# A change to a kernel

A Trainium2 kernel in Tile. Each change is traced through the code before it is run; then its result is given, and at the end why.

## The inputs

From the reference program:

~~~python
D_MODEL = 1024
BATCH = 1
SEQ = 2048
DEPTH = 1
CHUNK = 64
D_MIX = 2 * D_MODEL
D_MLSTM = D_MIX // 2
D_CONV = D_MIX - D_MLSTM
N_HEADS = 4
HEAD_DIM = D_MLSTM // N_HEADS
CONV_WIDTH = 31
D_IN_PROJ = 5 * D_MLSTM + 2 * N_HEADS + 3 * D_CONV
EPS = 1e-6
M_INIT = -1e30
kernel_name = "hybrid_mlstm_conformer_conv_block"
_first_inputs = setup_inputs
_narrow_inputs = setup_inputs
_drawn_inputs = setup_inputs
def setup_inputs(seed: int = 0) -> dict:
    key = jax.random.key(seed)
    ks = jax.random.split(key, 12)
    f32 = jnp.float32
    x = jax.random.normal(ks[0], (BATCH, SEQ, D_MODEL), f32)
    norm_g = 1.0 + 0.02 * jax.random.normal(ks[1], (DEPTH, D_MODEL), f32)
    w_in = jax.random.normal(ks[2], (DEPTH, D_MODEL, D_IN_PROJ), f32) * D_MODEL ** -0.5
    i_bias = 0.1 * jax.random.normal(ks[3], (DEPTH, N_HEADS), f32)
    f_bias = (jnp.linspace(3.0, 6.0, N_HEADS, dtype=f32)[None, :]
              + 0.1 * jax.random.normal(ks[4], (DEPTH, N_HEADS), f32))
    b_gates = jnp.concatenate([i_bias, f_bias], axis=-1)
    mh_norm_g = 1.0 + 0.02 * jax.random.normal(ks[5], (DEPTH, D_MLSTM), f32)
    conv_w = jax.random.normal(ks[6], (DEPTH, CONV_WIDTH, D_CONV), f32) * CONV_WIDTH ** -0.5
    conv_b = 0.02 * jax.random.normal(ks[7], (DEPTH, D_CONV), f32)
    conv_ln_g = 1.0 + 0.02 * jax.random.normal(ks[8], (DEPTH, D_CONV), f32)
    conv_ln_b = 0.02 * jax.random.normal(ks[9], (DEPTH, D_CONV), f32)
    w_out = jax.random.normal(ks[10], (DEPTH, D_MIX, D_MODEL), f32) * D_MIX ** -0.5
    final_norm_g = 1.0 + 0.02 * jax.random.normal(ks[11], (D_MODEL,), f32)
    return {"x": x, "norm_g": norm_g, "w_in": w_in, "b_gates": b_gates,
            "mh_norm_g": mh_norm_g, "conv_w": conv_w, "conv_b": conv_b,
            "conv_ln_g": conv_ln_g, "conv_ln_b": conv_ln_b, "w_out": w_out,
            "final_norm_g": final_norm_g}
def setup_inputs(seed=0):
    import zlib
    import numpy as np
    out = dict(_first_inputs(seed))
    spreads = {}
    factors = {'norm_g': 2.764,
     'mh_norm_g': 7.209,
     'conv_b': 6.48,
     'conv_ln_g': 8.0,
     'conv_ln_b': 8.0,
     'final_norm_g': 2.828}
    for name, (base, spread) in spreads.items():
        noise = np.random.default_rng([zlib.crc32(name.encode()), seed]).standard_normal(out[name].shape)
        drawn = base * np.exp(spread * noise) if base else spread * noise
        out[name] = __import__('jax').numpy.asarray(drawn.astype(out[name].dtype))
    for name, factor in factors.items():
        out[name] = (out[name] * factor).astype(out[name].dtype)
    return out
def setup_inputs(seed=0):
    out = dict(_narrow_inputs(seed))
    wider = {'mh_norm_g': 3.92, 'conv_ln_g': 5.44, 'conv_ln_b': 5.17, 'final_norm_g': 3.18}
    for name, times in wider.items():
        mean = out[name].mean()
        out[name] = (mean + times * (out[name] - mean)).astype(out[name].dtype)
    return out
def setup_inputs(seed=0):
    import zlib
    import numpy as np
    out = dict(_drawn_inputs(seed))
    spreads = {}
    factors = {}
    for name, (base, spread) in spreads.items():
        noise = np.random.default_rng([zlib.crc32(name.encode()), seed]).standard_normal(out[name].shape)
        drawn = base * np.exp(spread * noise) if base else spread * noise
        out[name] = __import__('jax').numpy.asarray(drawn.astype(out[name].dtype))
    for name, factor in factors.items():
        out[name] = (out[name] * factor).astype(out[name].dtype)
    return out
~~~

## The kernel

This version passes the check below.

~~~python
from collections import deque
from contextlib import ExitStack
import concourse.bass as bass
import concourse.tile as tile
from concourse import mybir
from concourse.bass import ds, ts
from concourse.masks import (
    make_identity,
    make_lower_triangular,
    make_upper_triangular,
)
from concourse._compat import with_exitstack
F32 = mybir.dt.float32
F32R = mybir.dt.float32r
AF = mybir.ActivationFunctionType
ALU = mybir.AluOpType
P = 128
D = 1024
SEQ = 2048
HT = 1024
NH = 4
HD = 256
L = 128
NCH = HT // L
NB = 8
CW = 31
EPS = 1e-6
BIG = 1e30
VW = HD + 2
V_NG, V_CB, V_LG, V_LB, V_MG, V_CW = 0, 8, 16, 24, 32, 40
NVEC = 40 + NB * CW
@with_exitstack
def hybrid_block_kernel(
    ctx: ExitStack,
    tc: tile.TileContext,
    x: bass.AP,
    xT: bass.AP,
    wu: bass.AP,
    wv0: bass.AP,
    wo: bass.AP,
    vecs: bass.AP,
    bg: bass.AP,
    fg: bass.AP,
    out: bass.AP,
):
    nc = tc.nc
    HP = 2000
    PUMP = 0.5
    WARM = 14
    PAD, ODD = 8, 48
    def pool(name, bufs, **kw):
        return ctx.enter_context(tc.tile_pool(name=name, bufs=bufs, **kw))
    cp = pool("cp", 1)
    up = pool("up", 8)
    wp = pool("wp", 4)
    rp = pool("rp", 2)
    k4p = pool("k4p", 7)
    ozp = pool("ozp", 4)
    vp = pool("vp", 4)
    cvp = pool("cvp", 2)
    yp = pool("yp", 1)
    nmp = pool("nmp", 2)
    k2p = pool("k2p", 4)
    mlp = pool("mlp", 2)
    sp = pool("sp", 2)
    gp = pool("gp", 1)
    gm = pool("gm", 5, space=bass.MemoryType.PSUM)
    tp = pool("tp", 1, space=bass.MemoryType.PSUM)
    acc = pool("acc", 2, space=bass.MemoryType.PSUM)
    dr = pool("dr", 1, space=bass.MemoryType.DRAM)
    ones = cp.tile([P, P], F32, name="ones")
    nc.gpsimd.memset(ones, 1.0)
    vec = cp.tile([P, NVEC], F32, name="vec")
    with tc.high_priority(offset=2 * HP):
        nc.scalar.dma_start(vec[:, :V_CW], vecs[:, :V_CW])
    wu_ = sp.tile([P, 1], F32, name="warm", bufs=1)
    nc.scalar.activation(wu_, ones[:, 0:1], AF.Sigmoid)
    wps = acc.tile([P, 512], F32, tag="acc", name="warm_ps")
    for i in range(WARM):
        nc.tensor.matmul(wps[:, :P], ones, ones, start=True, stop=True)
    ident = cp.tile([P, P], F32, name="ident")
    make_identity(nc, ident)
    invd = cp.tile([P, 1], F32, name="invd")
    nc.gpsimd.memset(invd, 1.0 / D)
    tri = cp.tile([P, P], F32, name="tri")
    make_upper_triangular(nc, tri, val=1.0, diag=True)
    maskb = cp.tile([P, P], F32, name="maskb")
    make_lower_triangular(nc, maskb, val=BIG, diag=False)
    nhalf = cp.tile([P, 8], F32, name="nhalf")
    nc.gpsimd.memset(nhalf, -0.5)
    epsc = cp.tile([P, 1], F32, name="epsc")
    nc.gpsimd.memset(epsc, EPS)
    econst = cp.tile([P, NCH], F32, name="econst")
    nc.gpsimd.memset(econst, 2.718281828459045)
    nc.sync.dma_start(vec[:, V_CW:], vecs[:, V_CW:])
    bgt = cp.tile([P, 8], F32, name="bgt")
    nc.sync.dma_start(bgt, bg[0].partition_broadcast(P))
    halo = cp.tile([P, NB, CW - 1], F32, name="halo")
    cp.tile([P, PAD], F32, name="pad")
    nc.gpsimd.memset(halo, 0.0)
    def col(base, i):
        return vec[:, base + i : base + i + 1]
    ysc = [dr.tile([P, NB, HT], F32, name=f"ysc{h}") for h in range(2)]
    zsc = [dr.tile([P, NB, HT], F32, name=f"zsc{h}") for h in range(2)]
    csc = [dr.tile([P, 2, VW], F32, name=f"csc{h}") for h in range(NH)]
    nsc = [dr.tile([NH, HT], F32, name=f"nsc{h}") for h in range(2)]
    mixs = [dr.tile([P, 16, 512], F32, name=f"mixs{b}") for b in range(4)]
    bgq = deque()
    credit = [0.0]
    def push(cost, fn):
        bgq.append((cost, fn))
    hold = [0]
    pin = [False]
    def in_turn(ins):
        if pin[0]:
            tc.keep_in_program_order(ins)
            pin[0] = False
    def pump(us):
        credit[0] += us
        if hold[0] > 0:
            hold[0] -= 1
            credit[0] = min(credit[0], 25.0)
            return
        while bgq and credit[0] > 0:
            cost, fn = bgq.popleft()
            fn()
            credit[0] -= cost
        if not bgq:
            credit[0] = min(credit[0], 0.0)
    def drain():
        while bgq:
            bgq.popleft()[1]()
        credit[0] = 0.0
    mlq = deque()
    gq = []
    def gate_step(everything=False):
        while gq:
            if gq[0][0] > 0 and not everything:
                gq[0][0] -= 1
                return
            try:
                gq[0][0] = next(gq[0][1]) - 1
            except StopIteration:
                gq.clear()
            if not everything:
                return
    def ml_slot():
        gate_step()
        if mlq:
            for fn in mlq.popleft():
                fn()
    def ml_drain():
        while mlq:
            ml_slot()
    def first_hand():
        return tc.high_priority(offset=HP)
    wsrc = []
    wtile = {}
    wstate = {"raw": 0, "prep": 0}
    raws = {}
    def w_load(j):
        ap, n, _ = wsrc[j]
        r = rp.tile([P, 1056], F32, tag="raw", name=f"wr{j}")
        raws[j] = (r, n)
        if j > 0:
            with first_hand():
                nc.sync.dma_start(r[:, : 2 * n], ap)
    def w_first(half):
        r, n = raws[0]
        with first_hand():
            (nc.sync if half else nc.scalar).dma_start(
                r[:, half * n : (half + 1) * n], wsrc[0][0][:, 2 * half : 2 * half + 2, :]
            )
    def w_prep(i):
        with first_hand():
            w_prep_(i)
    def w_prep_(i):
        r, n = raws[i // 2]
        odd = wsrc[i // 2][2]
        s = r[:, (i % 2) * n : (i % 2 + 1) * n]
        both = wp.tile([P, 1152], F32R, tag="w", name=f"w{i}")
        o2 = 576 if n == 528 else odd + 512
        hi, lo = both[:, odd : odd + n], both[:, o2 : o2 + n]
        nc.scalar.copy(hi, s)
        nc.gpsimd.tensor_tensor(out=lo, in0=s, in1=hi.bitcast(F32), op=ALU.subtract)
        wtile[i] = (hi, lo)
    WAHEAD = 3
    def w_advance(i):
        while wstate["prep"] <= min(i + WAHEAD, 2 * len(wsrc) - 1):
            k = wstate["prep"]
            while wstate["raw"] <= min(k // 2 + 1, len(wsrc) - 1):
                w_load(wstate["raw"])
                wstate["raw"] += 1
            w_prep(k)
            wstate["prep"] += 1
    uh, ul = {}, {}
    rstd = {}
    sums = {}
    def u_rstd(hf):
        sm = sums[hf]
        rs = sp.tile([P, NCH], F32, tag="rs8", name=f"rs_{hf}")
        rb = cp.tile([P, HT], F32, tag="rb", name=f"rb_{hf}")
        for g in range(2):
            ps = acc.tile([P, 512], F32, tag="acc", name=f"us_{hf}_{g}")
            for i in range(4):
                o = g * 512 + i * P
                nc.tensor.matmul(ps[:, i : i + 1], sm[:, o : o + P], invd, start=True, stop=True)
            rg = rs[:, 4 * g : 4 * g + 4]
            nc.vector.tensor_scalar(out=rg, in0=ps[:, 0:4], scalar1=EPS, scalar2=None, op0=ALU.add)
            nc.gpsimd.tensor_tensor(out=rg, in0=rg, in1=nhalf[:, 0:4], op=ALU.pow)
            bc = bcast_cols(rg, 4, f"u{hf}_{g}")
            nc.scalar.copy(rb[:, g * 512 : (g + 1) * 512], bc[:, :512])
        rstd["c"], rstd["b"] = rs, rb
    def bcast_cols(cols, n, nm):
        ps = acc.tile([P, 512], F32, tag="acc", name=f"bc_{nm}")
        dg = k2p.tile([P, 4, P], F32, tag="k2", name=f"dg_{nm}")
        nc.vector.tensor_tensor(
            out=dg[:, :n], in0=ident.unsqueeze(1).broadcast_to([P, n, P]),
            in1=cols.unsqueeze(2).broadcast_to([P, n, P]), op=ALU.mult,
        )
        nc.tensor.matmul(ps[:, : n * P], ones, dg[:, :n].rearrange("p a b -> p (a b)"), start=True, stop=True)
        return ps
    def utiles(key):
        both = up.tile([P, 2048], F32R, tag="u", name=f"u_{key[0]}_{key[1]}")
        h_, l_ = both[:, :1024], both[:, 1024:]
        uh[key], ul[key] = h_, l_
        return h_, l_
    def split(key, src):
        h_, l_ = utiles(key)
        nc.scalar.copy(h_, src)
        nc.vector.tensor_tensor(out=l_, in0=src, in1=h_.bitcast(F32), op=ALU.subtract)
    def u_kc(hf, kc, parts=1):
        with first_hand():
            r = k4p.tile([P, HT], F32, tag="k4", name=f"xr_{hf}_{kc}")
            h_, l_ = utiles((f"u{hf}", kc))
            n = HT // parts
            for i in range(parts):
                nc.sync.dma_start(r[:, i * n : (i + 1) * n], xT[hf, kc][:, i * n : (i + 1) * n])
            for i in range(parts):
                sl = slice(i * n, (i + 1) * n)
                nc.scalar.activation(h_[:, sl], r[:, sl], AF.Identity, scale=col(V_NG, kc))
                nc.vector.scalar_tensor_tensor(
                    out=l_[:, sl], in0=r[:, sl], scalar=col(V_NG, kc), in1=h_[:, sl].bitcast(F32),
                    op0=ALU.mult, op1=ALU.subtract,
                )
        if kc == 0:
            sums[hf] = ozp.tile([P, HT], F32, tag="oz", name=f"sm_{hf}")
            nc.scalar.activation(sums[hf], r, AF.Square)
        else:
            nc.scalar.activation(r, r, AF.Square)
            nc.vector.tensor_tensor(out=sums[hf], in0=sums[hf], in1=r, op=ALU.add)
    mraw = {}
    def m_load(b, kp):
        r = cvp.tile([P, 1024], F32, tag="c", name=f"mr_{b}_{kp}")
        nc.sync.dma_start(r.rearrange("p (a t) -> p a t", a=2), mixs[b][:, 2 * kp : 2 * kp + 2, :])
        mraw[b, kp] = r
    def m_kc(b, kp):
        with first_hand():
            for j in range(kp, min(kp + 2, 8)):
                if (b, j) not in mraw:
                    m_load(b, j)
            split((f"m{b}", kp), mraw[b, kp])
    wpos = [0]
    def unit(kind, nk, kpt, ncol, opnd, evac, step_us=2.6, hook=None, toks=None, ntail=0):
        ps = [gm.tile([P, 512], F32, tag="gm", name=f"gm_{wpos[0]}_{i}") for i in range(4)]
        base = wpos[0]
        def products(kc, i):
            wh, wl = wtile[base + kc // kpt]
            o = (kc % kpt) * ncol
            ah, al = opnd(kc)
            first, last = kc == 0, kc == nk - 1
            for pi, (wt, at) in enumerate(((wh, ah), (wh, al), (wl, ah))):
                st, sp_ = first and pi == 0, last and pi == 2
                if kind == "fm":
                    cb, tb = i % 2, i // 2
                    nc.tensor.matmul(
                        ps[i], wt[:, o + cb * P : o + (cb + 1) * P], at[:, tb * 512 : (tb + 1) * 512],
                        start=st, stop=sp_,
                    )
                elif kind == "tm2":
                    for t2 in range(2):
                        t = 2 * i + t2
                        nc.tensor.matmul(
                            ps[i][:, t2 * 256 : (t2 + 1) * 256], at[:, t * P : (t + 1) * P],
                            wt[:, o : o + ncol],
                            start=st and t2 == 0, stop=sp_, skip_group_check=True,
                        )
                else:
                    t = toks[i]
                    nc.tensor.matmul(
                        ps[i][:, :ncol], at[:, t * P : (t + 1) * P], wt[:, o : o + ncol],
                        start=st, stop=sp_,
                    )
        tail = nk - ntail
        for kc in range(tail):
            w_advance(base + kc // kpt)
            if hook is not None:
                hook(kc)
            for i in range(4):
                products(kc, i)
            ml_slot()
            pump(step_us * PUMP)
        for kc in range(tail, nk):
            w_advance(base + kc // kpt)
        wpos[0] += nk // kpt
        for i in range(4):
            for kc in range(tail, nk):
                products(kc, i)
            if hook is not None:
                for kc in range(tail + i * ntail // 4, tail + (i + 1) * ntail // 4):
                    hook(kc)
            with first_hand():
                evac(i, ps[i])
            for _ in range(ntail // 4):
                ml_slot()
                pump(step_us * PUMP)
    q_t, k_t, v_t, oz_t = {}, {}, {}, {}
    gate = {}
    def ev_q(hf, h):
        def f(i, ps):
            cb, tb = i % 2, i // 2
            if cb == 0:
                q_t[h, tb] = k4p.tile([P, 2, 512], F32, tag="k4", name=f"q_{hf}_{h}_{tb}")
            nc.scalar.copy(q_t[h, tb][:, cb, :], ps)
        return f
    def ev_k(hf, h):
        def f(i, ps):
            cb, tb = i % 2, i // 2
            if cb == 0:
                k_t[h, tb] = k4p.tile([P, 2, 512], F32, tag="k4", name=f"k_{hf}_{h}_{tb}")
            nc.scalar.activation(k_t[h, tb][:, cb, :], ps, AF.Identity, scale=HD ** -0.5)
        return f
    def v_alloc(hf, h, i):
        v_t[h, i] = vp.tile([P, 2, 2, VW], F32R, tag="v", name=f"v_{hf}_{h}_{i}")
        vf = v_t[h, i].bitcast(F32)
        nc.gpsimd.memset(vf[:, :, :, HD:VW], 0.0)
        nc.gpsimd.memset(vf[:, 0, :, HD : HD + 1], 1.0)
    def v_split(v, j, ps, rc):
        nc.scalar.activation(v[:, 0, j, :HD], ps, AF.Identity, scale=rc)
        nc.vector.scalar_tensor_tensor(
            out=v[:, 1, j, :HD], in0=ps, scalar=rc, in1=v[:, 0, j, :HD].bitcast(F32),
            op0=ALU.mult, op1=ALU.subtract,
        )
    def ev_v(hf, h):
        def f(i, ps):
            v_alloc(hf, h, i)
            for j in range(2):
                v_split(
                    v_t[h, i], j, ps[:, j * HD : (j + 1) * HD], rstd["c"][:, 2 * i + j : 2 * i + j + 1]
                )
        return f
    def ev_v0(hf, g, gt):
        def f(i, ps):
            t = 4 * g + i
            if t % 2 == 0:
                v_alloc(hf, 0, t // 2)
            rc = rstd["c"][:, t : t + 1]
            v_split(v_t[0, t // 2], t % 2, ps[:, :HD], rc)
            nc.vector.scalar_tensor_tensor(
                out=gt[:, t, :], in0=ps[:, HD : HD + 8], scalar=rc, in1=bgt, op0=ALU.mult, op1=ALU.add
            )
        return f
    def ev_o(hf, h):
        def f(i, ps):
            oz_t[h, i] = ozp.tile([P, 2, 2, HD], F32, tag="oz", name=f"oz_{hf}_{h}_{i}")
            for j in range(2):
                nc.scalar.activation(
                    oz_t[h, i][:, 0, j], ps[:, j * HD : (j + 1) * HD], AF.Sigmoid,
                    scale=rstd["c"][:, 2 * i + j : 2 * i + j + 1],
                )
        return f
    def ev_z(hf, h):
        def f(i, ps):
            t = oz_t[h, i]
            for j in range(2):
                pv = ps[:, j * HD : (j + 1) * HD]
                rc = rstd["c"][:, 2 * i + j : 2 * i + j + 1]
                nc.scalar.activation(t[:, 1, j], pv, AF.Sigmoid, scale=rc)
                nc.vector.scalar_tensor_tensor(
                    out=t[:, 1, j], in0=pv, scalar=rc, in1=t[:, 1, j], op0=ALU.mult, op1=ALU.mult
                )
        return f
    def gates(hf, gt):
        n = NH * NCH
        def t32(nm, bufs=None):
            return gp.tile([P, NH, NCH], F32, name=f"{nm}{hf}", tag=nm, bufs=bufs)
        iv = gt[:, :, 0:4].rearrange("p c h -> p h c")
        fv = gt[:, :, 4:8].rearrange("p c h -> p h c")
        mn = t32("g_mn")
        nc.vector.tensor_scalar(out=mn, in0=fv, scalar1=0.0, scalar2=None, op0=ALU.min)
        na = t32("g_na")
        nc.vector.tensor_scalar(out=na, in0=fv, scalar1=0.0, scalar2=None, op0=ALU.max)
        nc.vector.tensor_tensor(out=na, in0=mn, in1=na, op=ALU.subtract)
        y = t32("g_y")
        for h in range(NH):
            nc.gpsimd.tensor_tensor(out=y[:, h], in0=econst, in1=na[:, h], op=ALU.pow)
        s = t32("g_s")
        nc.vector.tensor_scalar(out=s, in0=y, scalar1=2.0, scalar2=None, op0=ALU.add)
        nc.vector.reciprocal(s, s)
        nc.vector.tensor_tensor(out=s, in0=s, in1=y, op=ALU.mult)
        s2 = t32("g_na")
        nc.vector.tensor_tensor(out=s2, in0=s, in1=s, op=ALU.mult)
        p = t32("g_y")
        nc.vector.tensor_scalar(out=p, in0=s2, scalar1=1.0 / 17, scalar2=None, op0=ALU.mult)
        for d in (15, 13, 11, 9, 7, 5, 3):
            nc.vector.scalar_tensor_tensor(out=p, in0=p, scalar=1.0 / d, in1=s2, op0=ALU.add, op1=ALU.mult)
        nc.vector.scalar_tensor_tensor(out=p, in0=p, scalar=1.0, in1=s, op0=ALU.add, op1=ALU.mult)
        lf = t32("g_na")
        nc.vector.scalar_tensor_tensor(out=lf, in0=p, scalar=-2.0, in1=mn, op0=ALU.mult, op1=ALU.add)
        yield 5
        hold[0] = 0
        pin[0] = True
        ps = acc.tile([P, 512], F32, tag="acc", name=f"g_ps{hf}")
        nc.tensor.matmul(ps[:, :n], tri, lf.rearrange("p a b -> p (a b)"), start=True, stop=True)
        b = t32("g_s")
        nc.vector.tensor_copy(b, ps[:, :n].rearrange("p (a b) -> p a b", a=NH))
        a = t32("g_a", 2)
        nc.vector.tensor_tensor(out=a, in0=iv, in1=b, op=ALU.subtract)
        yield 2
        ps2 = acc.tile([P, 512], F32, tag="acc", name=f"g_ps2{hf}")
        nc.tensor.transpose(ps2[:n, 0:P], a.rearrange("p a b -> p (a b)"), ident)
        nc.tensor.transpose(ps2[:n, P : 2 * P], b.rearrange("p a b -> p (a b)"), ident)
        ab = gp.tile([n, 2 * P], F32, tag="g_ab", name=f"g_ab{hf}")
        nc.vector.tensor_copy(ab, ps2[:n, : 2 * P])
        cm = gp.tile([n, P], F32, tag="g_cm", name=f"g_cm{hf}")
        nc.vector.tensor_tensor_scan(
            out=cm, data0=ab[:, :P], data1=ab[:, :P], initial=-3e38, op0=ALU.max, op1=ALU.max
        )
        yield 3
        ps3 = acc.tile([P, 512], F32, tag="acc", name=f"g_ps3{hf}")
        nc.tensor.matmul(ps3[0:1, 0:n], cm[:, P - 1 : P], ident[:n, :n], start=True, stop=True)
        nc.tensor.matmul(ps3[0:1, n : 2 * n], ab[:, 2 * P - 1 : 2 * P], ident[:n, :n], start=True, stop=True)
        rw = gp.tile([1, 2, NH, NCH], F32, tag="g_rw", name=f"g_rw{hf}")
        nc.vector.tensor_copy(rw.rearrange("o a h c -> o (a h c)"), ps3[0:1, : 2 * n])
        mp = gp.tile([1, NH, NCH + 1], F32, tag="g_mp", name=f"g_mp{hf}", bufs=2)
        if hf == 0:
            nc.vector.memset(mp[:, :, 0:1], -BIG)
        else:
            nc.vector.tensor_copy(mp[:, :, 0:1], gate["mp"][:, :, NCH : NCH + 1])
        gate["mp"] = mp
        for h in range(NH):
            nc.vector.tensor_tensor_scan(
                out=mp[:, h, 1:], data0=rw[:, 0, h, :], data1=rw[:, 1, h, :],
                initial=mp[:, h, 0:1], op0=ALU.max, op1=ALU.add,
            )
        r2 = gp.tile([1, 2, NH, NCH], F32, tag="g_r2", name=f"g_r2{hf}")
        nc.vector.tensor_copy(r2[:, 0], mp[:, :, :NCH])
        nc.vector.tensor_tensor(out=r2[:, 1], in0=r2[:, 0], in1=rw[:, 0], op=ALU.max)
        r2f = r2.rearrange("o a h c -> o (a h c)")
        yield 5
        ps4 = acc.tile([P, 512], F32, tag="acc", name=f"g_ps4{hf}")
        nc.tensor.matmul(ps4[:, : 2 * n], ones[0:1, :], r2f, start=True, stop=True)
        nc.tensor.matmul(ps4[:n, P : P + 1], r2f[:, :n], ones[0:1, 0:1], start=True, stop=True)
        bc = gp.tile([P, 2, NH, NCH], F32, tag="g_bc", name=f"g_bc{hf}", bufs=2)
        nc.vector.tensor_copy(bc.rearrange("p a h c -> p (a h c)"), ps4[:, : 2 * n])
        mc = gp.tile([n, 1], F32, tag="g_mc", name=f"g_mc{hf}")
        nc.vector.tensor_copy(mc, ps4[:n, P : P + 1])
        nm = cm
        nc.vector.tensor_scalar(out=nm, in0=cm, scalar1=mc, scalar2=-1.0, op0=ALU.max, op1=ALU.mult)
        nc.sync.dma_start(nsc[hf].rearrange("h (c t) -> (h c) t", c=NCH), nm)
        yield 3
        ps5 = acc.tile([P, 512], F32, tag="acc", name=f"g_ps5{hf}")
        nc.tensor.transpose(ps5[:, :n], nm, ident[:n, :n])
        en = t32("g_en", 2)
        nc.vector.tensor_tensor(out=en, in0=ps5[:, :n].rearrange("p (a b) -> p a b", a=NH), in1=b, op=ALU.subtract)
        wa = t32("g_wa", 2)
        nc.vector.tensor_tensor(out=wa, in0=a, in1=bc[:, 1], op=ALU.subtract)
        so = t32("g_so", 2)
        nc.vector.tensor_tensor(out=so, in0=bc[:, 0], in1=bc[:, 1], op=ALU.subtract)
        for t in (en, wa, so):
            nc.scalar.activation(t, t, AF.Exp)
        rc = rstd["c"]
        ri = gp.tile([P, NCH], F32, name=f"g_ri{hf}", tag="g_ri")
        nc.vector.reciprocal(ri, rc)
        nc.vector.tensor_tensor(out=en, in0=en, in1=ri.unsqueeze(1).broadcast_to([P, NH, NCH]), op=ALU.mult)
        nc.vector.tensor_tensor(out=wa, in0=wa, in1=rc.unsqueeze(1).broadcast_to([P, NH, NCH]), op=ALU.mult)
        gate["rc"] = rc
        gate["a"], gate["en"], gate["wa"], gate["so"], gate["bc"] = a, en, wa, so, bc
    def mlstm(hf, h):
        ml_drain()
        gate_step(True)
        a, en, wa, so, bc, rc = (gate[k] for k in ("a", "en", "wa", "so", "bc", "rc"))
        cs = mlp.tile([P, 2, VW], F32, tag="cs", name=f"cs_{hf}_{h}")
        if hf == 1:
            nc.sync.dma_start(cs, csc[h])
        SP, STG = 3, (0, 2, 3, 4)
        slots = [[] for _ in range(SP * (NCH - 1) + STG[3] + 1)]
        dec = {}
        def decay(tb):
            def f():
                nm = nmp.tile([P, 4, P], F32, tag="nm", name=f"nm_{hf}_{h}_{tb}")
                nc.sync.dma_start(
                    nm.rearrange("p c t -> p (c t)"),
                    nsc[hf][h, tb * 512 : (tb + 1) * 512].partition_broadcast(P),
                )
                ee = nmp.tile([P, 4, P], F32, tag="nm", name=f"ee_{hf}_{h}_{tb}")
                nc.gpsimd.tensor_tensor(
                    out=ee, in0=nm, in1=maskb.unsqueeze(1).broadcast_to([P, 4, P]), op=ALU.subtract
                )
                dec[tb] = (nm, ee)
            return f
        chl = {}
        def halves(f, shape, tag, nm_, bufs=1):
            hi = mlp.tile([P, *shape], F32R, tag=tag + "h", name=f"{tag}h_{nm_}", bufs=bufs)
            lo = mlp.tile([P, *shape], F32R, tag=tag + "l", name=f"{tag}l_{nm_}", bufs=bufs)
            nc.scalar.copy(hi, f)
            nc.vector.tensor_tensor(out=lo, in0=f, in1=hi.bitcast(F32), op=ALU.subtract)
            return hi, lo
        def state_split(d, nm_):
            chl[d] = halves(cs[:, d], [VW], f"c{d}", nm_)
        def products3(ps, a2, b2, start, stop):
            (ah, al), (bh, bl) = a2, b2
            for i, (x_, y_) in enumerate(((ah, bh), (ah, bl), (al, bh))):
                nc.tensor.matmul(ps, x_, y_, start=start and i == 0, stop=stop and i == 2)
        if hf == 1:
            for d in range(2):
                state_split(d, f"{hf}_{h}_i")
        def chunk(c):
            tb, cc = c // 4, c % 4
            q, k = q_t[h, tb], k_t[h, tb]
            nm_ = f"{hf}_{h}_{c}"
            first = hf == 0 and c == 0
            sl = slice(cc * P, (cc + 1) * P)
            last = hf == 1 and c == NCH - 1
            v = [v_t[h, c // 2][:, i, c % 2, :] for i in range(2)]
            sg = oz_t[h, c // 2][:, 0, c % 2, :]
            sz = oz_t[h, c // 2][:, 1, c % 2, :]
            t = {}
            def s0():
                nm, ee = dec[tb]
                tc.keep_in_program_order(
                    nc.scalar.activation(ee[:, cc], ee[:, cc], AF.Exp, bias=a[:, h, c : c + 1])
                )
                sk = tp.tile([P, 512], F32, tag="tp", name=f"sk_{nm_}")
                for d in range(2):
                    nc.tensor.matmul(sk[:, :P], k[:, d, sl], q[:, d, sl], start=d == 0, stop=d == 1)
                if not last:
                    for d in range(2):
                        nc.tensor.transpose(sk[:, (d + 1) * P : (d + 2) * P], k[:, d, sl], ident)
                w = mlp.tile([P, P + 1], F32, tag="w", name=f"w_{nm_}", bufs=1)[:, :P]
                nc.vector.scalar_tensor_tensor(
                    out=w, in0=sk[:, :P], scalar=rc[:, c : c + 1], in1=ee[:, cc], op0=ALU.mult, op1=ALU.mult
                )
                if not last:
                    kw = mlp.tile([P, 2, HD], F32R, tag="kw", name=f"kw_{nm_}")
                    wac = wa[:, h, c : c + 1]
                    nc.scalar.activation(kw[:, 0], sk[:, P : P + HD], AF.Identity, scale=wac)
                    nc.vector.scalar_tensor_tensor(
                        out=kw[:, 1], in0=sk[:, P : P + HD], scalar=wac, in1=kw[:, 0].bitcast(F32),
                        op0=ALU.mult, op1=ALU.subtract,
                    )
                    t["kw"] = kw
                t["w"] = halves(w, [P], "ws", nm_)
                if not first:
                    tc.keep_in_program_order(
                        nc.scalar.activation(nm[:, cc], nm[:, cc], AF.Exp, bias=bc[:, 0, h, c : c + 1])
                    )
                    qs = mlp.tile([P, 2, P], F32, tag="qs", name=f"qs_{nm_}", bufs=1)
                    nc.vector.tensor_tensor(
                        out=qs, in0=q[:, :, sl], in1=nm[:, cc : cc + 1, :].broadcast_to([P, 2, P]), op=ALU.mult
                    )
                    t["qs"] = halves(qs, [2, P], "qss", nm_)
            def state(d):
                if last:
                    return
                kv = acc.tile([P, 512], F32, tag="acc", name=f"kv_{nm_}_{d}")
                sd = slice(d * P, (d + 1) * P)
                kw = t["kw"]
                products3(kv[:, :VW], (kw[:, 0, sd], kw[:, 1, sd]), v, True, True)
                if first:
                    nc.vector.tensor_copy(cs[:, d], kv[:, :VW])
                else:
                    nc.vector.scalar_tensor_tensor(
                        out=cs[:, d], in0=cs[:, d], scalar=so[:, h, c : c + 1],
                        in1=kv[:, :VW], op0=ALU.mult, op1=ALU.add,
                    )
                if c == NCH - 1:
                    if d == 1:
                        nc.sync.dma_start(csc[h], cs)
                else:
                    state_split(d, nm_)
            def s1():
                num = acc.tile([P, 512], F32, tag="acc", name=f"num_{nm_}")
                products3(num[:, :VW], t["w"], v, True, first)
                if not first:
                    qh, ql = t["qs"]
                    for d in range(2):
                        products3(num[:, :VW], (qh[:, d], ql[:, d]), chl[d], False, d == 1)
                state(0)
                dn = sp.tile([P, 1], F32, tag="dn", name=f"dn_{nm_}")
                dc = num[:, HD : HD + 1]
                nc.vector.tensor_scalar(
                    out=dn, in0=dc, scalar1=-1.0, scalar2=en[:, h, c : c + 1], op0=ALU.mult, op1=ALU.max
                )
                nc.vector.tensor_tensor(out=dn, in0=dn, in1=dc, op=ALU.max)
                nc.vector.reciprocal(dn, dn)
                hm = mlp.tile([P, HD + 1], F32, tag="hm", name=f"hm_{nm_}")
                nc.gpsimd.memset(hm[:, HD:], EPS ** 0.5 * HD ** 0.5)
                nc.vector.scalar_tensor_tensor(
                    out=hm[:, :HD], in0=num[:, :HD], scalar=dn, in1=sg, op0=ALU.mult, op1=ALU.mult
                )
                sq = mlp.tile([P, HD + 2], mybir.dt.bfloat16, tag="w", name=f"sq_{nm_}", bufs=1)[:, : HD + 1]
                ss = sp.tile([P, 1], F32, tag="ss", name=f"ss_{nm_}")
                nc.scalar.activation(sq, hm, AF.Square, scale=HD ** -0.5, accum_out=ss)
                nc.gpsimd.tensor_tensor(out=ss, in0=ss, in1=nhalf[:, 0:1], op=ALU.pow)
                t["hm"], t["ss"] = hm, ss
            def s2():
                state(1)
                hm = t["hm"][:, :HD]
                nc.vector.scalar_tensor_tensor(
                    out=hm, in0=hm, scalar=t["ss"], in1=sz, op0=ALU.mult, op1=ALU.mult
                )
            def s3():
                hm = t["hm"]
                mt = tp.tile([P, 512], F32, tag="tp", name=f"mt_{nm_}")
                for d in range(2):
                    nc.tensor.transpose(mt[:, d * P : (d + 1) * P], hm[:, d * P : (d + 1) * P], ident)
                if cc % 2 == 0:
                    dec["mo"] = k2p.tile([P, 2, 256], F32, tag="k2", name=f"mo_{nm_}")
                mo = dec["mo"]
                for d in range(2):
                    nc.scalar.activation(
                        mo[:, d, (cc % 2) * P : (cc % 2 + 1) * P], mt[:, d * P : (d + 1) * P],
                        AF.Identity, scale=col(V_MG, 2 * h + d),
                    )
                if cc % 2 == 1:
                    nc.sync.dma_start(
                        mixs[2 * hf + tb][:, 2 * h : 2 * h + 2, (cc - 1) * P : (cc + 1) * P], mo
                    )
            for i, fn in enumerate((s0, s1, s2, s3)):
                slots[SP * c + STG[i]].insert(0, fn)
        for c in range(NCH):
            chunk(c)
        decay(0)()
        slots[SP * 2 + 1].append(decay(1))
        mlq.extend(slots)
    convs = deque()
    def ev_glu(hf, b):
        st = {}
        def f(i, ps):
            cb, tb = i % 2, i // 2
            if i == 0:
                while convs and bgq and len(convs) >= 2:
                    bgq.popleft()[1]()
                convs.append(b)
                c = cvp.tile([P, CW - 1 + HT], F32, tag="c", name=f"c_{hf}_{b}")
                st["c"] = c
                nc.gpsimd.tensor_copy(c[:, : CW - 1], halo[:, b, :])
            c = st["c"]
            sl = slice(CW - 1 + tb * 512, CW - 1 + (tb + 1) * 512)
            rbt = rstd["b"][:, tb * 512 : (tb + 1) * 512]
            if cb == 0:
                nc.vector.tensor_tensor(out=c[:, sl], in0=ps, in1=rbt, op=ALU.mult)
                return
            g = k2p.tile([P, 512], F32, tag="k2", name=f"g_{hf}_{b}_{tb}")
            nc.vector.tensor_tensor(out=g, in0=ps, in1=rbt, op=ALU.mult)
            nc.scalar.activation(g, g, AF.Sigmoid)
            nc.gpsimd.tensor_tensor(out=c[:, sl], in0=c[:, sl], in1=g, op=ALU.mult)
            if tb == 1:
                if hf == 0:
                    nc.gpsimd.tensor_copy(halo[:, b, :], c[:, HT:])
                conv(hf, b, c)
        return f
    def conv(hf, b, c):
        hold_ = {}
        NP = 1
        H2 = HT // NP
        def tap0():
            hold_["y"] = yp.tile([P, HT], F32, tag="y", name=f"y_{hf}_{b}")
            for i in range(NP):
                ins = nc.vector.tensor_scalar(
                    out=hold_["y"][:, i * H2 : (i + 1) * H2], in0=c[:, i * H2 : (i + 1) * H2],
                    scalar1=col(V_CW, b * CW), scalar2=col(V_CB, b), op0=ALU.mult, op1=ALU.add,
                )
                tc.keep_in_program_order(ins)
        def tap(j):
            def f():
                for i in range(NP):
                    y = hold_["y"][:, i * H2 : (i + 1) * H2]
                    tc.keep_in_program_order(nc.vector.scalar_tensor_tensor(
                        out=y, in0=c[:, j + i * H2 : j + (i + 1) * H2], scalar=col(V_CW, b * CW + j), in1=y,
                        op0=ALU.mult, op1=ALU.add,
                    ))
            return f
        def fin():
            y = hold_["y"]
            nc.sync.dma_start(ysc[hf][:, b, :], y)
            convs.popleft()
        push(0.6, tap0)
        for j in range(1, CW):
            push(1.15, tap(j))
        push(0.1, fin)
    def ev_zc(hf, j):
        def f(i, ps):
            cb, tb = i % 2, i // 2
            t = k2p.tile([P, 512], F32, tag="k2", name=f"zc_{hf}_{j}_{i}")
            nc.vector.tensor_tensor(out=t, in0=ps, in1=rstd["b"][:, tb * 512 : (tb + 1) * 512], op=ALU.mult)
            nc.scalar.activation(t, t, AF.Silu)
            nc.sync.dma_start(zsc[hf][:, 2 * j + cb, tb * 512 : (tb + 1) * 512], t)
        return f
    def layernorm(hf, blk):
        t0 = blk * 256
        nm_ = f"{hf}_{blk}"
        st = {}
        def load():
            st["y"] = []
            for g in range(2):
                t = k4p.tile([P, 4, 256], F32, tag="k4", name=f"ly_{nm_}_{g}")
                nc.sync.dma_start(t, ysc[hf][:, 4 * g : 4 * g + 4, t0 : t0 + 256])
                st["y"].append(t)
        def block_sum(y0, y1, q):
            nc.vector.tensor_tensor(out=q, in0=y0, in1=y1, op=ALU.add)
            nc.vector.tensor_tensor(out=q[:, 0:2], in0=q[:, 0:2], in1=q[:, 2:4], op=ALU.add)
            nc.vector.tensor_tensor(out=q[:, 0], in0=q[:, 0], in1=q[:, 1], op=ALU.add)
        def add_y():
            st["s"] = k4p.tile([P, 4, 256], F32, tag="k4", name=f"ls_{nm_}")
            block_sum(st["y"][0], st["y"][1], st["s"])
        def mean():
            ps = acc.tile([P, 512], F32, tag="acc", name=f"lm_{nm_}")
            nc.tensor.matmul(ps[:, :256], ones, st["s"][:, 0], start=True, stop=True)
            m = mlp.tile([P, 256], F32, tag="lnm", name=f"lnm_{nm_}", bufs=1)
            nc.scalar.mul(m, ps[:, :256], 1.0 / D)
            st["m"] = m
        def center(g):
            def f():
                y = st["y"][g]
                in_turn(nc.vector.tensor_tensor(
                    out=y, in0=y, in1=st["m"].unsqueeze(1).broadcast_to([P, 4, 256]), op=ALU.subtract
                ))
                q = k4p.tile([P, 4, 256], F32, tag="k4", name=f"lq_{nm_}_{g}")
                nc.scalar.activation(q, y, AF.Square)
                st["q", g] = q
            return f
        def add_sq():
            block_sum(st["q", 0], st["q", 1], st["q", 0])
        def var():
            q = st["q", 0]
            ps = acc.tile([P, 512], F32, tag="acc", name=f"lv_{nm_}")
            for i in range(2):
                nc.tensor.matmul(ps[:, i : i + 1], q[:, 0, i * P : (i + 1) * P], invd, start=True, stop=True)
            rs = sp.tile([P, 2], F32, tag="lrs", name=f"lrs_{nm_}")
            nc.vector.tensor_scalar(out=rs, in0=ps[:, 0:2], scalar1=EPS, scalar2=None, op0=ALU.add)
            nc.gpsimd.tensor_tensor(out=rs, in0=rs, in1=nhalf[:, 0:2], op=ALU.pow)
            bc = bcast_cols(rs, 2, f"l{nm_}")
            m = mlp.tile([P, 256], F32, tag="lnm", name=f"lnr_{nm_}", bufs=1)
            nc.scalar.copy(m, bc[:, :256])
            st["m"] = m
            st["z"] = []
            for g in range(2):
                t = k4p.tile([P, 4, 256], F32, tag="k4", name=f"lz_{nm_}_{g}")
                nc.sync.dma_start(t, zsc[hf][:, 4 * g : 4 * g + 4, t0 : t0 + 256])
                st["z"].append(t)
        def scale(g):
            def f():
                y = st["y"][g]
                nc.vector.tensor_tensor(
                    out=y, in0=y, in1=st["m"].unsqueeze(1).broadcast_to([P, 4, 256]), op=ALU.mult
                )
                for i in range(4):
                    b = 4 * g + i
                    nc.scalar.activation(y[:, i], y[:, i], AF.Silu, scale=col(V_LG, b), bias=col(V_LB, b))
            return f
        def fin(g):
            def f():
                y = st["y"][g]
                nc.vector.tensor_tensor(out=y, in0=y, in1=st["z"][g], op=ALU.mult)
                nc.sync.dma_start(
                    mixs[2 * hf + blk // 2][:, 8 + 4 * g : 12 + 4 * g, (blk % 2) * 256 : (blk % 2 + 1) * 256], y
                )
            return f
        push(0.1, load)
        push(2.1, add_y)
        push(0.1, mean)
        push(1.1, center(0))
        push(1.1, center(1))
        push(2.1, add_sq)
        push(0.6, var)
        push(1.1, scale(0))
        push(1.1, scale(1))
        push(1.1, fin(0))
        push(1.1, fin(1))
    WID = {}
    n = 0
    for b in range(NB):
        WID["g", b] = n
        n += 1
    for h in range(NH):
        for nm in ("o", "z", "q", "k") + (("v",) if h else ()):
            WID[nm, h] = n
            n += 1
    for j in range(4):
        WID["c", j] = n
        n += 1
    seq = []
    for hf in range(2):
        s = [("g", 0)] if hf else [("q", 0), ("g", 0)]
        for h in range(NH):
            s += [("v", h)] + ([("g", 1)] if h == 0 else []) + [("o", h), ("z", h)]
            s += [("q", h), ("k", h)] if hf or h else [("k", h)]
            if h < 3:
                s += [("g", 2 * h + 2), ("g", 2 * h + 3)]
        s += [("c", j) for j in range(4)]
        seq.append(s)
        for u in s:
            if u == ("v", 0):
                for _ in range(2):
                    for g in range(2):
                        wsrc.append((wv0[g], 528, 0))
            else:
                for g in range(2):
                    wsrc.append((wu[WID[u], g], 512, ODD if u[0] in "ozv" else 0))
    for b in range(4):
        for nn in range(2):
            for g in range(8):
                wsrc.append((wo[nn, g], 512, 0))
    w_load(0)
    wstate["raw"] = 1
    w_first(0)
    w_prep(0)
    u_kc(0, 0, 2)
    w_first(1)
    w_prep(1)
    wstate["prep"] = 2
    for kc in range(1, 8):
        u_kc(0, kc)
        if kc == 3:
            w_load(1)
            wstate["raw"] = 2
            w_advance(0)
    for hf in range(2):
        gt = gp.tile([P, NCH, 8], F32, tag="g_gt", name=f"gt{hf}")
        key = f"u{hf}"
        def opnd(kc, key=key):
            return uh[key, kc], ul[key, kc]
        s = seq[hf]
        hold[0] = 10**6
        for ui, (nm, i) in enumerate(s):
            hook = None
            if (hf, ui) == (0, 1):
                def hook(kc):
                    if kc == 3:
                        u_rstd(0)
            if ui == len(s) - 1:
                if hf == 0:
                    def hook(kc):
                        if kc >= 1:
                            u_kc(1, kc - 1)
                else:
                    def hook(kc):
                        if kc >= 1:
                            m_kc(0, kc - 1)
            if nm == "g":
                unit("fm", 8, 2, 256, opnd, ev_glu(hf, i), hook=hook)
            elif nm == "c":
                unit("fm", 8, 2, 256, opnd, ev_zc(hf, i), hook=hook)
            elif nm == "q":
                unit("fm", 8, 2, 256, opnd, ev_q(hf, i), hook=hook)
            elif nm == "k":
                unit("fm", 8, 2, 256, opnd, ev_k(hf, i), hook=hook)
                mlstm(hf, i)
            elif nm == "o":
                unit("tm2", 8, 2, 256, opnd, ev_o(hf, i), hook=hook)
            elif nm == "z":
                unit("tm2", 8, 2, 256, opnd, ev_z(hf, i), hook=hook)
            elif i > 0:
                unit("tm2", 8, 2, 256, opnd, ev_v(hf, i), hook=hook)
            else:
                for g in range(2):
                    unit("tm", 8, 2, 264, opnd, ev_v0(hf, g, gt), step_us=1.35, toks=[4 * g + i for i in range(4)])
                gq.append([0, gates(hf, gt)])
                gate_step()
        if hf == 0:
            u_kc(1, 7)
            u_rstd(1)
        else:
            m_kc(0, 7)
        if hf == 1:
            ml_drain()
            drain()
        for blk in range(4):
            layernorm(hf, blk)
    fgt = yp.tile([P, D], F32, tag="y", name="fgt")
    nc.sync.dma_start(fgt, fg[0].partition_broadcast(P))
    ht, fss = {}, {}
    def ev_out(b, nn):
        def f(i, ps):
            t = ht[b, i]
            hs = slice(nn * 512, (nn + 1) * 512)
            tail = b == 3
            nc.vector.tensor_tensor(out=t[:, hs], in0=ps, in1=t[:, hs], op=ALU.add)
            sq = k2p.tile([P, 512], F32, tag="k2", name=f"fsq_{b}_{i}_{nn}")
            ss = sp.tile([P, 1], F32, tag=f"fss{nn}", name=f"fss_{b}_{i}_{nn}", bufs=4)
            nc.scalar.activation(sq, t[:, hs], AF.Square, scale=D ** -0.5, accum_out=ss)
            if nn == 0:
                nc.gpsimd.tensor_tensor(out=ss, in0=ss, in1=epsc, op=ALU.add)
                fss[b, i] = ss
                if tail:
                    nc.vector.tensor_tensor(out=t[:, hs], in0=t[:, hs], in1=fgt[:, hs], op=ALU.mult)
                return
            nc.gpsimd.tensor_tensor(out=ss, in0=ss, in1=fss[b, i], op=ALU.add)
            nc.gpsimd.tensor_tensor(out=ss, in0=ss, in1=nhalf[:, 0:1], op=ALU.pow)
            t0 = b * 512 + i * P
            if tail:
                nc.vector.scalar_tensor_tensor(
                    out=t[:, hs], in0=t[:, hs], scalar=ss, in1=fgt[:, hs], op0=ALU.mult, op1=ALU.mult
                )
                if i < 3:
                    nc.vector.tensor_scalar(out=t[:, :512], in0=t[:, :512], scalar1=ss, scalar2=None, op0=ALU.mult)
                else:
                    nc.scalar.activation(t[:, :512], t[:, :512], AF.Identity, scale=ss)
                nc.sync.dma_start(out[0, t0 : t0 + P, hs], t[:, hs])
                (nc.sync if i < 3 else nc.scalar).dma_start(out[0, t0 : t0 + P, :512], t[:, :512])
                return
            nc.vector.scalar_tensor_tensor(out=t, in0=t, scalar=ss, in1=fgt, op0=ALU.mult, op1=ALU.mult)
            nc.sync.dma_start(out[0, t0 : t0 + P, :], t)
        return f
    for b in range(4):
        if b == 2:
            drain()
        for nn in range(2):
            hook = None
            if nn == 0:
                def hook(kc, b=b):
                    if kc >= 8 and kc % 2 == 0:
                        i = kc // 2 - 4
                        ht[b, i] = ozp.tile([P, D], F32, tag="oz", name=f"ht_{b}_{i}")
                        t0 = b * 512 + i * P
                        nc.sync.dma_start(ht[b, i], x[t0 : t0 + P, :])
            elif b < 3:
                def hook(kc, b=b):
                    if kc >= 2 and kc % 2 == 0:
                        m_kc(b + 1, kc // 2 - 1)
            def opnd(kc, b=b):
                h_, l_ = uh[f"m{b}", kc // 2], ul[f"m{b}", kc // 2]
                o = (kc % 2) * 512
                return h_[:, o : o + 512], l_[:, o : o + 512]
            unit("tm", 16, 1, 512, opnd, ev_out(b, nn), hook=hook, toks=[0, 1, 2, 3],
                 ntail=4 if (b, nn) == (3, 1) else 0)
        if b < 3:
            m_kc(b + 1, 7)
def kernel(x, norm_g, w_in, b_gates, mh_norm_g, conv_w, conv_b, conv_ln_g, conv_ln_b, w_out, final_norm_g):
    import numpy as np
    import concourse.bacc as _bacc
    import concourse.tile as _tile
    from concourse.bass_utils import run_bass_kernel_spmd as _run
    x = np.asarray(x)[0]
    w = np.asarray(w_in)[0]
    q0, k0, v0, o0, z0 = (i * 1024 for i in range(5))
    g0 = 5 * 1024
    a0 = g0 + 8
    s0, c0 = a0 + 1024, a0 + 2048
    def cols(idx):
        return w[:, idx].reshape(2, 4, P, len(idx)).transpose(0, 2, 1, 3)
    r = np.arange
    us = []
    for b in range(NB):
        us.append(cols(np.concatenate([a0 + b * 128 + r(128), s0 + b * 128 + r(128)])))
    for h in range(NH):
        for base in (o0, z0, q0, k0) + ((v0,) if h else ()):
            us.append(cols(base + h * 256 + r(256)))
    for j in range(4):
        us.append(cols(c0 + j * 256 + r(256)))
    wo = np.asarray(w_out)[0].reshape(8, 2, P, 2, 512).transpose(3, 0, 2, 1, 4)
    def fm(a):
        return np.asarray(a).reshape(8, P).T
    cw = np.asarray(conv_w)[0].reshape(CW, 8, P).transpose(2, 1, 0).reshape(P, NB * CW)
    arrays = {
        "x": x,
        "xT": x.T.reshape(8, P, 2, HT).transpose(2, 0, 1, 3),
        "wu": np.stack(us),
        "wv0": cols(np.concatenate([v0 + r(256), g0 + r(8)])),
        "wo": wo,
        "vecs": np.concatenate(
            [fm(norm_g[0]), fm(conv_b[0]), fm(conv_ln_g[0]), fm(conv_ln_b[0]), fm(mh_norm_g[0]), cw], axis=1
        ),
        "bg": np.asarray(b_gates).reshape(1, 8),
        "fg": np.asarray(final_norm_g).reshape(1, D),
    }
    arrays = {f"in_{k}": np.ascontiguousarray(v) for k, v in arrays.items()}
    nc = _bacc.Bacc("TRN2", target_bir_lowering=False, num_devices=1)
    args = [
        nc.dram_tensor(k, v.shape, mybir.dt.from_np(v.dtype), kind="ExternalInput").ap() for k, v in arrays.items()
    ]
    o = nc.dram_tensor("out_0", (1, SEQ, D), F32, kind="ExternalOutput").ap()
    with _tile.TileContext(nc, schedule_with_timeline_sim=True) as tc:
        hybrid_block_kernel(tc, *args, o)
    res = _run(nc, [arrays], core_ids=[0])
    return res.results[0]["out_0"]
~~~

## The check

Each version is built for the chip and then run in the instruction-level simulator with its race detector on. The run must end, and the outputs must be finite and agree with the reference within bounds. A version can fail by a data race, a semaphore race, a deadlock, NaN or inf, wrong values, a read of memory that it has not written, or a refusal by the build. The simulator fills memory that was never written with NaN and refuses most reads of bytes that still belong to an earlier tile. Tile gives a tile its slot at its first write; tiles of one tag take their slots in the order in which the code first writes them, while other ready work may be reordered; a deadlock over slots is found when the kernel is built.

## Change 1, to the kernel above

~~~diff
--- before.py
+++ after.py
@@ -45,7 +45,6 @@
 ):
     nc = tc.nc
     HP = 2000
-    PUMP = 0.5
     WARM = 14
     PAD, ODD = 8, 48
     def pool(name, bufs, **kw):
@@ -107,6 +106,7 @@
     mixs = [dr.tile([P, 16, 512], F32, name=f"mixs{b}") for b in range(4)]
     bgq = deque()
     credit = [0.0]
+    rate = [0.5]
     def push(cost, fn):
         bgq.append((cost, fn))
     hold = [0]
@@ -119,7 +119,7 @@
         credit[0] += us
         if hold[0] > 0:
             hold[0] -= 1
-            credit[0] = min(credit[0], 25.0)
+            credit[0] = min(credit[0], 25.0 if rate[0] == 0.5 else 6.0)
             return
         while bgq and credit[0] > 0:
             cost, fn = bgq.popleft()
@@ -299,7 +299,7 @@
             for i in range(4):
                 products(kc, i)
             ml_slot()
-            pump(step_us * PUMP)
+            pump(step_us * rate[0])
         for kc in range(tail, nk):
             w_advance(base + kc // kpt)
         wpos[0] += nk // kpt
@@ -313,7 +313,7 @@
                 evac(i, ps[i])
             for _ in range(ntail // 4):
                 ml_slot()
-                pump(step_us * PUMP)
+                pump(step_us * rate[0])
     q_t, k_t, v_t, oz_t = {}, {}, {}, {}
     gate = {}
     def ev_q(hf, h):
@@ -635,6 +635,7 @@
         slots[SP * 2 + 1].append(decay(1))
         mlq.extend(slots)
     convs = deque()
+    later = deque()
     def ev_glu(hf, b):
         st = {}
         def f(i, ps):
@@ -690,6 +691,9 @@
         for j in range(1, CW):
             push(1.15, tap(j))
         push(0.1, fin)
+        if hf == 1 and 3 <= b <= 6:
+            for _ in range(len(later) // (7 - b)):
+                bgq.append(later.popleft())
     def ev_zc(hf, j):
         def f(i, ps):
             cb, tb = i % 2, i // 2
@@ -768,17 +772,10 @@
                     mixs[2 * hf + blk // 2][:, 8 + 4 * g : 12 + 4 * g, (blk % 2) * 256 : (blk % 2 + 1) * 256], y
                 )
             return f
-        push(0.1, load)
-        push(2.1, add_y)
-        push(0.1, mean)
-        push(1.1, center(0))
-        push(1.1, center(1))
-        push(2.1, add_sq)
-        push(0.6, var)
-        push(1.1, scale(0))
-        push(1.1, scale(1))
-        push(1.1, fin(0))
-        push(1.1, fin(1))
+        return [
+            (0.1, load), (2.1, add_y), (0.1, mean), (1.1, center(0)), (1.1, center(1)), (2.1, add_sq),
+            (0.6, var), (1.1, scale(0)), (1.1, scale(1)), (1.1, fin(0)), (1.1, fin(1)),
+        ]
     WID = {}
     n = 0
     for b in range(NB):
@@ -834,6 +831,8 @@
             return uh[key, kc], ul[key, kc]
         s = seq[hf]
         hold[0] = 10**6
+        if hf == 1:
+            rate[0] = 0.58
         for ui, (nm, i) in enumerate(s):
             hook = None
             if (hf, ui) == (0, 1):
@@ -878,7 +877,7 @@
             ml_drain()
             drain()
         for blk in range(4):
-            layernorm(hf, blk)
+            (bgq if hf else later).extend(layernorm(hf, blk))
     fgt = yp.tile([P, D], F32, tag="y", name="fgt")
     nc.sync.dma_start(fgt, fg[0].partition_broadcast(P))
     ht, fss = {}, {}
~~~

### Trace

1. Hunks in order.
   - `PUMP` goes. `rate = [0.5]` feeds both `pump` calls, and becomes 0.58 for half 1.
   - The credit cap while held is 25.0 in half 0 and 6.0 in half 1.
   - A deque `later` is added.
   - `conv` moves `len(later) // (7 - b)` entries into `bgq` for half 1, b = 3..6.
   - `layernorm` returns its 11 entries. Half 0 puts them in `later`, half 1 in `bgq`.
   - No tile shape or bufs changes. The emission place of the half 0 layernorm changes, which touches tags k4 (7), acc (2), k2 (4), lnm (1) and lrs (2).

2. Names and counts. `later` and `rate` exist before their first use. `later` holds 4 × 11 = 44 entries: b=3 takes 44//4 = 11, b=4 33//3 = 11, b=5 22//2 = 11, b=6 11//1 = 11. Each transfer is one whole block, and nothing is lost.

3. Is `mixs[0]` written before `m_kc(0, ...)` reads it in the last "c" unit? The queue is conv3, LN0, conv4, LN1, conv5, LN2, conv6, LN3, conv7. At `ev_glu(1, 7)` the loop `while convs and bgq and len(convs) >= 2` pops past fin of conv5, hence past LN0 and LN1, the two writers of `mixs[0]` planes 8..15. `mixs[1]` is read after the `drain()` of half 1. `ysc[0]` and `zsc[0]` are per half and filled earlier. The DRAM data order holds.

4. Where did the half 0 layernorm run before? At release in half 1, credit was 25 + 1.3. By the end of g1 it reached about 30, by o0 40.6, by z0 51, against 4 × 11.5 = 46 of work. All four blocks were emitted before `ev_q(1, 0)`, so no q or k tile of half 1 was then live in tag k4. The new place has to be counted afresh.

5. Credit by hand for half 1. One kc gives 2.6 × 0.58 = 1.508, a unit 12.064. A conv costs 0.6 + 30 × 1.15 + 0.1 = 35.2.
   - Half 0 ends with `bgq` empty: after g7 at most 70.4 of work meets nine units of 10.4. Held credit then rises to 6.
   - The gates yield 5, so `hold[0] = 0` comes at kc 4 of g1. Credit given by the end of g1 is 12.03.
   - o0, z0, q0, k0, g2 bring the total to 72.35. conv0 and conv1 need 70.4, so the queue empties at kc 6 of g2, and credit is clipped to 0.
   - g2 pushes conv2. g3 pushes conv3 and LN0. g3, v1, o1, z1, q1, k1 give 72.38.
   - conv2 and conv3 spend 70.4. At kc 6 of k1 (70.88) `load` and `add_y` are popped, leaving -0.22 after kc 7.

6. k4 tiles at that point. Head 0's q and k are done: its 26 slots ran in g2, g3, v1 and o1. Live are `q_t[1,0]`, `q_t[1,1]`, then `ly_0`, `ly_1`, `ls`: 5. The evacuation of k1 writes `k_t[1,0]` and `k_t[1,1]`: 7. The tag is exactly full.

7. g4, kc 0. `ml_slot` emits s0 of chunk 0, then credit is 1.29: `mean` (1.19 left), `center(0)` (0.09 left), `center(1)` (-1.01). `mean` is the last reader of `ls`, so its slot goes to `lq_0_0_0`. Then `center(1)` writes `lq_0_0_1` by `nc.scalar.activation(q, y, AF.Square)`. Holders are two q, two k, `ly_0`, `ly_1` (both read until `fin`), and `lq_0_0_0` (read by `add_sq` and `var`). That is 7 of 7, with an eighth tile wanted.

8. Could a holder be freed by reordering other ready work? The LN holders cannot: `add_sq` needs both lq tiles, and `scale` needs `m` of `var`. `q_t[1,1]` and `k_t[1,1]` last until chunk 7. `q_t[1,0]` and `k_t[1,0]` last until s0 of chunk 3, at slot SP*3 = 9, which is kc 1 of g5. The question is whether s0 of chunk 3 can run without `lq_0_0_1`.

9. Position of `var`. kc 1: credit 0.50, `add_sq` popped, -1.60. kc 2: -0.09. kc 3: 1.41, so `var` emits `lv_0_0` in tag acc, after slot 3. The acc tile `num` of chunk 1 is emitted in s1 at slot 3 + 2 = 5. Tiles of one tag are first written in code order, so `num_1_1_1` follows `lv_0_0`. `lv_0_0` is written by a matmul reading `st["q", 0]` after `add_sq`, hence after `lq_0_0_1`.

10. From `num_1_1_1` to chunk 3. hm of chunk 1 reads num. `mt_1_1_1` (s3, slot 3 + 4 = 7) transposes hm into tag tp, which has one buffer. `sk_1_1_3` (slot 9) comes after `mt_1_1_1` in tag tp and needs its slot. The last reads of `k_t[1,0]` are the matmuls and transposes into `sk_1_1_3`; `q_t[1,0]` is read there and in `qs`, later in that s0. Tag "w" of mlp, one buffer shared by `w_` and `sq_`, ties `w_3` to `num_2` as well.

11. The cycle: `lq_0_0_1` waits for a k4 slot; the earliest release needs `sk_1_1_3`; that needs `mt_1_1_1`, then `num_1_1_1`, then `lv_0_0` by acc order, then `lq_0_0_1`. It does not depend on engine timing, as the emission order is fixed in Python. What `tc.keep_in_program_order` does exactly is not printed; it can only add edges and is not needed here.

12. Remaining places. `pin[0]` still marks the first `center(0)`, now between taps of conv3 and conv4. k2 and lnm tiles are written and consumed in LN order. No new operand or engine form appears, and no space grows.

13. Weighing: data order through DRAM holds and names are sound. The k4 tag needs eight tiles with seven slots while head 1's q and k are live, and the acc and tp orders close the loop on every schedule. The forecast is that the build finds a slot deadlock.

Verdict before the run: it deadlocks (chance of passing: 5 in 100).

### Result

The version deadlocked.

~~~text
DeadlockException: Deadlock detected!
Tile nm_1_1_1_11663 (needed by I-11664, InstDMACopy from kernel.py::492) is waiting for a slot of tag 'nm' of pool 'nmp' (bufs=2); all of that tag's slots are held by ee_1_1_0_11344, nm_1_1_0_11342.
Tile cs_1_3_15105 (needed by I-15106, InstDMACopy from kernel.py::485) is waiting for a slot of tag 'cs' of pool 'mlp' (bufs=2); all of that tag's slots are held by cs_1_1_11332, cs_1_2_13214.
Tile v_1_2_0_12398 (needed by I-12399, InstMemset from kernel.py::336) is waiting for a slot of tag 'v' of pool 'vp' (bufs=4); all of that tag's slots are held by v_1_1_0_10550, v_1_1_1_10557, v_1_1_2_10564, v_1_1_3_10571.
Tile c_1_6_13530 (needed by I-13531, InstTensorCopy from kernel.py::649) is waiting for a slot of tag 'c' of pool 'cvp' (bufs=2); all of that tag's slots are held by c_1_4_11667, c_1_5_12005.
Tile lq_0_0_1_11395 (needed by I-11396, InstActivation from kernel.py::735) is waiting for a slot of tag 'k4' of pool 'k4p' (bufs=7); all of that tag's slots are held by k_1_1_0_11326, k_1_1_1_11329, lq_0_0_0_11392, ly_0_0_0_11306, ly_0_0_1_11308, q_1_1_0_11187, q_1_1_1_11190.
Tile hm_1_1_3_11836 (needed by I-11837, InstMemset from kernel.py::598) is waiting for a slot of tag 'hm' of pool 'mlp' (bufs=2); all of that tag's slots are held by hm_1_1_1_11587, hm_1_1_2_11721.
Tile sk_1_1_2_11614 (needed by I-11615, InstMatmult from kernel.py::536) is waiting for a slot of tag 'tp' of pool 'tp' (bufs=1); all of that tag's slots are held by mt_1_1_0_11539.
Tile gm_200_1_12018 (needed by I-12030, InstMatmult from kernel.py::283) is waiting for a slot of tag 'gm' of pool 'gm' (bufs=5); all of that tag's slots are held by gm_192_1_11347, gm_192_3_11349, gm_196_1_11680, gm_196_3_11682, gm_200_0_12017.
Tile wr104_12315 (needed by I-12316, InstDMACopy from kernel.py::167) is waiting for a slot of tag 'raw' of pool 'rp' (bufs=2); all of that tag's slots are held by wr102_11912, wr103_12111.
[cut]
~~~

## Trying a fix

Steps 7 to 11 hold: `lq_0_0_1` is refused a slot of `k4` (7), held by the four q and k tiles of head 1, `ly_0_0_0`, `ly_0_0_1` and `lq_0_0_0`. The repair tried here caps a layernorm block at three `k4` tiles; the later pair `lz` repeats the slip.

~~~diff
--- before.py
+++ after.py
@@ -713,11 +713,15 @@
                 nc.sync.dma_start(t, ysc[hf][:, 4 * g : 4 * g + 4, t0 : t0 + 256])
                 st["y"].append(t)
-        def block_sum(y0, y1, q):
-            nc.vector.tensor_tensor(out=q, in0=y0, in1=y1, op=ALU.add)
+        def load_z(g):
+            t = k4p.tile([P, 4, 256], F32, tag="k4", name=f"lz_{nm_}_{g}")
+            nc.sync.dma_start(t, zsc[hf][:, 4 * g : 4 * g + 4, t0 : t0 + 256])
+            st["z", g] = t
+        def fold(q):
             nc.vector.tensor_tensor(out=q[:, 0:2], in0=q[:, 0:2], in1=q[:, 2:4], op=ALU.add)
             nc.vector.tensor_tensor(out=q[:, 0], in0=q[:, 0], in1=q[:, 1], op=ALU.add)
         def add_y():
             st["s"] = k4p.tile([P, 4, 256], F32, tag="k4", name=f"ls_{nm_}")
-            block_sum(st["y"][0], st["y"][1], st["s"])
+            nc.vector.tensor_tensor(out=st["s"], in0=st["y"][0], in1=st["y"][1], op=ALU.add)
+            fold(st["s"])
         def mean():
             ps = acc.tile([P, 512], F32, tag="acc", name=f"lm_{nm_}")
@@ -732,10 +736,18 @@
                     out=y, in0=y, in1=st["m"].unsqueeze(1).broadcast_to([P, 4, 256]), op=ALU.subtract
                 ))
-                q = k4p.tile([P, 4, 256], F32, tag="k4", name=f"lq_{nm_}_{g}")
-                nc.scalar.activation(q, y, AF.Square)
-                st["q", g] = q
+                if g == 0:
+                    q = k4p.tile([P, 4, 256], F32, tag="k4", name=f"lq_{nm_}_{g}")
+                    nc.scalar.activation(q, y, AF.Square)
+                    st["q", 0] = q
+                    return
+                total = st["q", 0]
+                for i in range(2):
+                    sl = slice(2 * i, 2 * i + 2)
+                    q = k2p.tile([P, 2, 256], F32, tag="k2", name=f"lq_{nm_}_{g}_{i}")
+                    nc.scalar.activation(q, y[:, sl], AF.Square)
+                    nc.vector.tensor_tensor(out=total[:, sl], in0=total[:, sl], in1=q, op=ALU.add)
             return f
         def add_sq():
-            block_sum(st["q", 0], st["q", 1], st["q", 0])
+            fold(st["q", 0])
         def var():
             q = st["q", 0]
@@ -750,9 +762,5 @@
             nc.scalar.copy(m, bc[:, :256])
             st["m"] = m
-            st["z"] = []
-            for g in range(2):
-                t = k4p.tile([P, 4, 256], F32, tag="k4", name=f"lz_{nm_}_{g}")
-                nc.sync.dma_start(t, zsc[hf][:, 4 * g : 4 * g + 4, t0 : t0 + 256])
-                st["z"].append(t)
+            load_z(0)
         def scale(g):
             def f():
@@ -768,8 +776,10 @@
             def f():
                 y = st["y"][g]
-                nc.vector.tensor_tensor(out=y, in0=y, in1=st["z"][g], op=ALU.mult)
+                nc.vector.tensor_tensor(out=y, in0=y, in1=st["z", g], op=ALU.mult)
                 nc.sync.dma_start(
                     mixs[2 * hf + blk // 2][:, 8 + 4 * g : 12 + 4 * g, (blk % 2) * 256 : (blk % 2 + 1) * 256], y
                 )
+                if g == 0:
+                    load_z(1)
             return f
         return [
~~~

A block now peaks at `ly_0`, `ly_1` and one of `ls`, `lq_0` or `lz_0`: three, plus four of q and k, makes 7 of 7. The squares of `ly_1` pass through `k2` tiles that are written and read inside one queue entry, beside at most one `mo`, under four slots. `lz_1` comes after the last use of `ly_0`. No pool grows and the order of additions stays. The remaining risk is an order held by `tc.keep_in_program_order`. Chance of passing: 86 in 100.

The patched version passed the check.

The run confirms that three `k4` tiles per layernorm block let the build and every check pass, though not on a chip. The patch cures the fault and keeps the spread blocks, the rate and the cap. It gives up loading both z tiles in `var`: `lz_1` now waits for `fin(0)`, and the squares of `ly_1` go through `k2` in two pieces. No hunk was run alone.

## Why change 1 failed

The build rule decides the case: tiles of one tag are first written in code order, so a tile that gets no slot also stops the later tiles of its tag. Before the change, all four blocks (46.4 of work) were emitted before `ev_q(1, 0)`, when no q or k tile of half 1 was live.

Step 10 gives a valid chain, but tag `tp` is blocked sooner. `sk_1_1_2` waits for `mt_1_1_0`, which is read into `mo_1_1_0` (slot 4). In tag `k2` that tile follows `dg_l0_0`, which `var` emits after slot 3 and which needs the squares of `lq_0_0_1`. This link is read from the code; the printed part of the message does not name it.

On a chip. The build stops while the instructions are being ordered, so no program exists and nothing reaches a chip.

The trace in hindsight. Steps 5 to 9 decide it, and they hold.

Step 3, "At `ev_glu(1, 7)` the loop": by the credit of step 5, conv5 has finished by then and `convs` holds only conv6, so the loop pops nothing. LN0 and LN1 stand ahead of conv5 in the queue, so both are still emitted before the read.

Step 4, "4 × 11.5 = 46": the costs sum to 11.6, so 46.4; still below 51.

Step 12, "k2 and lnm tiles are written and consumed in LN order": `k2` is shared with `mo` and `g` tiles, and that link was missed. The patched version keeps `k2` shared, but writes and reads its new tiles inside one queue entry.

To carry over. When queued work moves to another emission point, count the live tiles of each shared tag there, and follow every other tag it shares with the work that must free a slot, in emission order.
